# A change to a kernel

A Trainium2 kernel in raw Bass. Each change is traced through the code before it is run; then its result is given, and at the end why.

## The inputs

From the reference program:

~~~python
D_MODEL = 2048
BATCH = 1
SEQ = 256
DEPTH = 1
MEM_LEN = 256
NORM_EPS = 1e-6
SWA_Q_HEADS = 16
SWA_KV_HEADS = 4
SWA_HEAD_DIM = 64
SWA_WINDOW = 128
SWA_BLOCK = 128
SWA_Q_W = SWA_Q_HEADS * SWA_HEAD_DIM
SWA_KV_W = SWA_KV_HEADS * SWA_HEAD_DIM
RET_HEADS = 8
RET_HEAD_DIM = 128
RET_CHUNK = 128
RET_W = RET_HEADS * RET_HEAD_DIM
RET_ROPE_BASE = 10000.0
LRU_WIDTH = 1024
LRU_BLOCKS = 8
LRU_BLOCK_DIM = LRU_WIDTH // LRU_BLOCKS
LRU_CONV = 4
LRU_C = 8.0
N_BRANCH = 3
BRANCH_W = 1024
IN_SPLIT_SIZES = (SWA_Q_W, SWA_KV_W, SWA_KV_W,
                  RET_W, RET_W, RET_W, RET_W,
                  LRU_WIDTH, LRU_WIDTH,
                  D_MODEL, D_MODEL, D_MODEL)
IN_W = sum(IN_SPLIT_SIZES)
XATTN_HEADS = 4
XATTN_HEAD_DIM = D_MODEL // XATTN_HEADS
FFN_DIM = 5504
FFN_CONV = 3
kernel_name = "hybrid_swa_retention_rglru_convffn_trunk"
~~~

The reference program's inputs, by name, type and shape:

~~~text
x: float32 [1, 256, 2048]
mem: float32 [1, 256, 2048]
mem_norm_g: float32 [2048]
norm_mix_g: float32 [1, 2048]
w_in: float32 [1, 2048, 13824]
attn_sinks: float32 [1, 16]
lru_conv_w: float32 [1, 4, 1024]
lru_conv_b: float32 [1, 1024]
lru_wa: float32 [1, 8, 128, 128]
lru_ba: float32 [1, 1024]
lru_wx: float32 [1, 8, 128, 128]
lru_bx: float32 [1, 1024]
lru_lambda: float32 [1, 1024]
w_branch: float32 [1, 3, 1024, 2048]
w_out: float32 [1, 2048, 2048]
norm_xattn_g: float32 [1, 2048]
xattn_wq: float32 [1, 2048, 2048]
xattn_wkv: float32 [1, 2048, 4096]
xattn_wo: float32 [1, 2048, 2048]
norm_ffn_g: float32 [1, 2048]
ffn_w_up: float32 [1, 2048, 11008]
ffn_conv_w: float32 [1, 3, 5504]
ffn_conv_b: float32 [1, 5504]
ffn_w_down: float32 [1, 5504, 2048]
final_norm_g: float32 [2048]
~~~

## The kernel

This version passes the check below. Parts that the changes do not touch are left out, as marked.

~~~python
from contextlib import ExitStack
import numpy as np
import concourse.bass as bass
from concourse import mybir
P = 128
D = 2048
T = 256
KT = D // P
MEM = 256
EPS = 1e-6
BW = 1024
BT = BW // P
SWA_HEADS, SWA_KV, SWA_D = 16, 4, 64
RET_HEADS, RET_D = 8, 128
X_HEADS, X_D = 4, 512
F = 5504
FT = F // P
# ... lines 18 to 24 stand in the diff
G_VA = 1
G_RET = 8 * 8 // RING
G_BR = KT * 3 // RING
G_SQ = 4 * 8 // RING
G_UP = FT * 4 // RING
G0_VA = G_CH
G0_RET = G0_VA + G_VA
G0_BR = G0_RET + G_RET
# ... lines 33 to 35 left out
G0_V = G0_Q + G_SQ
G0_O = G0_V + G_SQ
# ... lines 38 to 41 left out
DOWN_ROWS = FT * P
V_MEM, V_MIX, V_X, V_FFN = 0, 16, 32, 48
# ... lines 44 to 54 left out
        self.eng, self.sem, self.n, self.off = eng, sem, 0, 0
# ... lines 56 to 61 left out
    def enter(self, i, per, first=0):
        self.start, self.per, self.first = self.n, per, first
# ... lines 64 to 68 left out
def trunk_kernel(nc, x_d, mem_d, stream_d, down_d, vecs_d, sinks_d, lru_w_d, final_g_d, consts_d, decay_d, out_d):
# ... lines 70 to 73 left out
    with ctx:
        def sb(name, shape, dt=f32):
            return ctx.enter_context(nc.sbuf_tensor(name, shape, dt))
        def sem(name):
            return ctx.enter_context(nc.semaphore(name))
        raw = sb("raw", [P, RING, UW])
        whi = sb("whi", [P, RING, UW], f32r)
        wlo = sb("wlo", [P, RING, UW], f32r)
        xT = sb("xT", [P, KT, 2 * T], f32r)
# ... lines 83 to 85 left out
        ss = sb("ss", [P, 5, 2, 4])
# ... lines 87 to 98 left out
        xr = at(0, "xr", [P, 2, D])
        xn = at(16, "xn", [P, 2, D])
        chT = at(32, "chT", [P, 26, T])
        va = at(58, "va", [P, 2, SWA_KV * SWA_D])
# ... lines 103 to 105 left out
        oaT = at(16, "oaT", [P, BT, 2 * T], f32r)
# ... lines 107 to 113 left out
        qkT = at(52, "qkT", [P, 2, 2 * T])
# ... lines 115 to 120 left out
        x1 = at(92, "x1", [P, 2, D])
# ... lines 122 to 133 left out
        junk = at(120, "junk", [P, 512])
        bank = [ctx.enter_context(nc.psum_tensor(f"bank{b}", [P, 512], f32)) for b in range(8)]
# ... lines 136 to 142 stand in the diff
        n_sq, n_xn, n_tr, n_hi, n_lo = (sem("norm_" + w) for w in ("sq", "xn", "tr", "hi", "lo"))
        l_xc, l_ps, l_sig, l_q, l_gelu, l_done = (sem("lru_" + w) for w in ("xc", "ps", "sig", "q", "gelu", "done"))
        r_prod = sem("ret_rope_prod")
        l_m, l_root, r_sg, r_stat, r_yn = (sem(w) for w in (
            "lru_m", "lru_root", "ret_silu_g", "ret_stat", "ret_yn"))
        lru_abs, lru_z, lru_consts = sem("lru_abs"), sem("lru_z"), sem("lru_consts")
        s_sc, s_max, s_exp, s_p, s_tr, s_pT, s_pv, s_hi, s_lo = (
            sem("swa_" + w) for w in ("sc", "max", "exp", "p", "tr", "pT", "pv", "hi", "lo"))
        r_rot, r_tr, r_qkT, r_sc, r_sT, r_y, r_silu, r_o, r_otr, r_hi, r_lo = (
            sem("ret_" + w) for w in ("rot", "tr", "qkT", "sc", "sT", "y", "silu", "o", "otr", "hi", "lo"))
        g_tanh, merged_done = sem("gate_tanh"), sem("merged_done")
        x_sc, x_max, x_exp, x_p, x_tr, x_pT, x_pv, x_hi, x_lo = (
            sem("xa_" + w) for w in ("sc", "max", "exp", "p", "tr", "pT", "pv", "hi", "lo"))
# ... lines 156 to 158 left out
        NORM = [(xr, xn, xT, V_MIX), (memr, memr, memT, V_MEM), (x1, x1n, xT, V_X), (x1, x2n, xT, V_FFN),
# ... lines 160 to 162 left out
        P_VA = 26
        P_RET = P_VA + 2
# ... lines 165 to 168 left out
        P_V = P_Q + KT
        P_O = P_V + 8
        P_UP = P_O + 8
        P_DOWN = P_UP + 2 * FT
        B_VA, B_RET, B_OUT, B_V, B_O, B_DOWN = 0, 1, 9, 13, 17, 21
# ... lines 174 to 178 left out
                    yield big, half, 1, 4 * big + 2, 2
# ... lines 180 to 185 stand in the diff
        @block.sync
# ... lines 187 to 192 stand in the diff
                for s in range(RING):
                    sp_eng.wait_ge(lo_ready, g * RING + (s + 1 - RING))
                    load(g, s)
            with sp_eng.Fori(0, DOWN_BLOCKS) as c:
                row = 0
                for u, k in enumerate(DOWN_K):
                    s = u % RING
                    sp_eng.wait_ge(lo_ready, c * len(DOWN_K) + (G0_DOWN * RING + u + 1 - RING))
                    src = down_d[bass.ds(c * DOWN_ROWS + row, k * P), :].rearrange("(p b) n -> p (b n)", p=P)
                    sp_eng.dma_start(raw[:, s, 0:512 * k], src).then_inc(raw_loaded[s], 16)
# ... lines 203 to 208 left out
        def _(pool):
# ... lines 210 to 213 left out
            for h in range(RET_HEADS):
# ... lines 215 to 229 left out
                pool.tensor_tensor(rot[:, h % 2, :, :, 64:P], rope_t[:, 2], rope_t[:, 3], ALU.add).then_inc(r_rot, 1)
# ... lines 231 to 234 left out
                pool.tensor_tensor(ret_y[:, h % 2, 1, :, :], ret_y[:, h % 2, 1, :, :], gate, ALU.add).then_inc(r_sg, 1)
            pool.wait_ge(r_lo, RET_HEADS)
            pool.dma_start(x1[:, :, :], x_d.rearrange("(t p) d -> p t d", p=P)).then_inc(x1_loaded, 16)
            pool.wait_ge(prod_free, P_OUT)
            pool.dma_start(memr[:, :, :], mem_d.rearrange("(t p) d -> p t d", p=P)).then_inc(mem_loaded, 16)
            pool.wait_ge(prod_free, P_UP)
            pool.dma_start(gfin[:, :], final_g_d[None, :].broadcast_to([P, D])).then_inc(gf_loaded, 16)
# ... lines 242 to 248 stand in the diff
                act.wait_ge(raw_loaded[s], (g + 1) * 16)
                if not first:
                    act.wait_ge(unit_used, g * RING + (s + 1 - RING))
                act.activation(whi[:, s, 0:width], raw[:, s, 0:width], ACT.Copy).then_inc(hi_ready, 1)
            def stage(g0, body_groups, iters, evac=None, first=0, side=None, after=None):
                def body(i):
                    for u in range(RING * body_groups):
                        if evac:
                            evac(i, u)
                        if side:
                            side(i * RING * body_groups + u)
                        hi_split(i * body_groups + (g0 + 1 + u // RING), u % RING)
                    if after:
                        after(i)
                if side or iters - first == 1:
                    for i in range(first, iters):
                        body(i)
# ... lines 266 to 279 stand in the diff
                for k in (2 * b, 2 * b + 1):
# ... lines 281 to 288 stand in the diff
            act.wait_ge(c_loaded, 32)
# ... lines 290 to 295 left out
            def lru_gates(n):
                tr, ti, a, th, y2 = (lru_t[:, n % 2, j, :] for j in (1, 2, 3, 4, 5))
                if n == 0:
                    act.wait_ge(lru_consts, 1)
                    act.wait_ge(prod_free, P_VA)
# ... lines 301 to 315 left out
            def swa_exp(n):
# ... lines 317 to 321 left out
                for j in range(tiles):
                    act.activation(swa_p[:, n % 2, j * w:(j + 1) * w], swa_s[:, n % 2, j * w:(j + 1) * w],
                                   ACT.Exp, bias=stat[:, 1, 4 * n + j:4 * n + j + 1],
                                   accum_out=stat[:, 2, 4 * n + j:4 * n + j + 1])
                act.activation(stat[:, 4, 4 * n:4 * n + tiles], stat[:, 3, 4 * n:4 * n + tiles],
                               ACT.Exp).then_inc(s_exp, 1)
            def swa_copy(n):
                act.wait_ge(s_tr, n + 1)
                if n >= 2:
                    act.wait_ge(s_pv, n - 1)
                act.activation(swa_pT[:, n % 2, :], bank[5][:, :], ACT.Copy).then_inc(s_pT, 1)
            def swa_hi(big):
                act.wait_ge(s_pv, 6 * big + 6)
                for j in range(2):
                    act.activation(oaT[:, 4 * big + 2 * j:4 * big + 2 * j + 2, 0:T],
# ... lines 337 to 353 stand in the diff
            stage(G0_RET, 2, 8, side=ret_side)
            def gate_evac(b):
                def evac(i, u):
                    if u % 3 == 1:
                        n = u // 3
                        act.wait_ge(unit_used, i * 12 + (RING * (G0_BR + G_BR * b) + u + 1))
                        act.wait_ge(prod_free, i * 8 + (P_BR + 2 * KT * b + 2 * n - 2))
# ... lines 361 to 388 stand in the diff
                        act.wait_ge(mem_loaded, 16)
                    squares(1, 2 * (u - 5))
                    squares(1, 2 * (u - 5) + 1)
# ... lines 392 to 394 left out
            def x1_side(u):
                if u < 4:
                    act.wait_ge(prod_free, P_K)
# ... lines 398 to 403 left out
            def x_exp_(h):
# ... lines 405 to 407 left out
                for t in range(2):
                    ins = act.activation(xp[:, h % 2, t * MEM:(t + 1) * MEM], bank[4][:, t * MEM:(t + 1) * MEM], ACT.Exp,
                                         scale=X_D ** -0.5, bias=stat[:, 1, 2 * h + t:2 * h + t + 1],
                                         accum_out=stat[:, 2, 2 * h + t:2 * h + t + 1])
                act.activation(stat[:, 4, 2 * h:2 * h + 2], stat[:, 1, 2 * h:2 * h + 2], ACT.Copy).then_inc(x_exp, 1)
            def x_hi_(h):
                for j in range(2):
                    act.wait_ge(x_pv, 2 * h + j + 1)
                    act.activation(xT[:, 4 * h + 2 * j:4 * h + 2 * j + 2, 0:T],
# ... lines 417 to 432 stand in the diff
                if u == 2:
                    act.wait_ge(prod_free, i * 2 + (P_UP + 1))
                    act.activation(ffn_t[:, 1, :], ffn_t[:, 0, :], ACT.Tanh, scale=0.5).then_inc(f_tanh, 1)
            stage(G0_UP, 1, FT, ffn_evac)
            def down_splits(c, last):
                for u in range(len(DOWN_K)):
# ... lines 439 to 448 stand in the diff
            def lo_split(g, s, width=UW):
                dve.wait_ge(hi_ready, g * RING + (s + 1))
                dve.tensor_tensor(wlo[:, s, 0:width], raw[:, s, 0:width], whi[:, s, 0:width].bitcast(f32),
                                  ALU.subtract).then_inc(lo_ready, 1)
            def stage(g0, body_groups, iters, evac=None, steps=0, first=0, side=None):
                def body(i):
                    for u in range(RING * body_groups):
                        if evac:
                            evac(i, u)
                        if side:
                            side(i * RING * body_groups + u)
                        lo_split(i * body_groups + (g0 + 1 + u // RING), u % RING)
                if side or iters - first == 1:
                    for i in range(first, iters):
                        body(i)
                else:
                    with dve.Fori(first, iters) as i:
                        step.enter(i, steps, first)
                        body(i)
                        step.leave(iters)
            def rsqrt(y, x, t):
                step.wait()
# ... lines 471 to 477 stand in the diff
                    step.did(dve.scalar_tensor_tensor(t, t, -0.5, x, ALU.mult, ALU.mult))
                    step.wait()
                    step.did(dve.scalar_tensor_tensor(y, t, 1.5, y, ALU.add, ALU.mult))
                step.wait()
            def norm_rstd(which):
                dve.wait_ge(n_sq, 8 * (which + 1))
# ... lines 484 to 487 left out
            def norm_scale(which, b):
                src, dst, _, _ = NORM[which]
# ... lines 490 to 493 left out
            def norm_lo(which, b):
                _, _, outT, g = NORM[which]
# ... lines 496 to 509 left out
            def copy_channels(g0, dest):
                def evac(i, u):
                    if u % 2 == 1:
                        dve.wait_ge(unit_used, i * 4 + (RING * g0 + u + 1))
                        out = dest(i, u // 2)
                        dve.tensor_copy(out, bank[u // 2][:, 0:T]).then_inc(prod_free, 1)
                return evac
            def wait_half(t, i, units, g0, b0):
                if t == 0:
# ... lines 519 to 531 stand in the diff
            s0, s1, s2, s3 = (sp[:, j, :] for j in range(4))
            dve.tensor_scalar(sp[:, 6, :], vecs[:, V_BA:V_BA + BT], 0.5, None, ALU.mult)
            dve.tensor_scalar(sp[:, 7, :], vecs[:, V_BX:V_BX + BT], 0.5, None, ALU.mult)
# ... lines 535 to 544 left out
            norm_scale(0, 2)
# ... lines 546 to 554 stand in the diff
            step.did(dve.reciprocal(s2, s2))
# ... lines 556 to 570 left out
            step.did(dve.tensor_tensor(s3, s3, s0, ALU.add))
# ... lines 572 to 577 stand in the diff
                if n >= 2:
                    dve.wait_ge(l_ps, n - 1)
                step.did(dve.tensor_scalar(xc, xin, w[3], vecs[:, V_CB + n:V_CB + n + 1], ALU.mult, ALU.add))
# ... lines 581 to 646 left out
            def swa_lo(big):
                for j in range(2):
                    dve.wait_ge(s_hi, 2 * big + j + 1)
                    tl = slice(4 * big + 2 * j, 4 * big + 2 * j + 2)
                    dve.tensor_tensor(oaT[:, tl, T:2 * T], bank[6 + j][:, :].rearrange("p (a b) -> p a b", a=2),
                                      oaT[:, tl, 0:T].bitcast(f32), ALU.subtract).then_inc(s_lo, 1)
            def swa_side(u):
                n = u // 4
                if n < len(SWA) and u % 4 == 0:
# ... lines 656 to 662 stand in the diff
                if n < BT and u % LRU_PERIOD == 0:
# ... lines 664 to 670 stand in the diff
            def ret_evac(i, u):
                if u == 7:
# ... lines 673 to 679 stand in the diff
                for t in range(2):
# ... lines 681 to 696 left out
                    dve.wait_ge(r_otr, h - 1)
# ... lines 698 to 716 stand in the diff
                    if u % 3 != 2:
                        return
                    n = u // 3
                    tile = bass.ds(i * 4 + n, 1)
                    tanh, term, total = (br_t[:, n % 2, j, :] for j in range(3))
                    mrg = merged[:, tile, :].rearrange("p a b -> p (a b)")
                    dve.wait_ge(g_tanh, i * 4 + (KT * b + n + 1))
                    dve.wait_ge(unit_used, i * 12 + (RING * (G0_BR + G_BR * b) + u + 1))
                    src = bank[(2 * n + 1) % 4][:, 0:T]
                    if b == 0:
                        dve.scalar_tensor_tensor(mrg, tanh, 1.0, src, ALU.add, ALU.mult).then_inc(prod_free, 2)
                        return
                    step.did(dve.scalar_tensor_tensor(term, tanh, 1.0, src, ALU.add, ALU.mult))
                    step.wait()
                    if b == 1:
                        dve.tensor_tensor(mrg, mrg, term, ALU.add).then_inc(prod_free, 2)
                        return
                    step.did(dve.tensor_tensor(total, mrg, term, ALU.add))
                    step.wait()
                    hi = mT[:, tile, 0:T].rearrange("p a b -> p (a b)")
                    lo = mT[:, tile, T:2 * T].rearrange("p a b -> p (a b)")
                    step.did(dve.tensor_scalar(hi, total, 0.5, None, ALU.mult))
                    step.wait()
# ... lines 740 to 754 stand in the diff
                if u == 8:
# ... lines 756 to 776 left out
            def x_lo_(h):
                for j in range(2):
                    dve.wait_ge(x_hi, 2 * h + j + 1)
                    tl = slice(4 * h + 2 * j, 4 * h + 2 * j + 2)
                    dve.tensor_tensor(xT[:, tl, T:2 * T], bank[6 + j][:, :].rearrange("p (a b) -> p a b", a=2),
                                      xT[:, tl, 0:T].bitcast(f32), ALU.subtract).then_inc(x_lo, 1)
            def x_side(u):
                h = u // 6
                cols = slice(2 * h, 2 * h + 2)
                if h < X_HEADS and u % 6 == 1:
                    dve.wait_ge(x_sc, h + 1)
                    step.did(dve.reduce_max(stat[:, 0, cols], bank[4][:, :].rearrange("p (a b) -> p a b", a=2), AX.X))
# ... lines 789 to 795 stand in the diff
                    for t in range(2):
                        part = xp[:, h % 2, t * MEM:(t + 1) * MEM]
                        ins = dve.tensor_scalar(part, part, stat[:, 3, 2 * h + t:2 * h + t + 1], None, ALU.mult)
# ... lines 799 to 808 stand in the diff
                if u == 1:
                    dve.wait_ge(unit_used, i * 4 + (RING * G0_UP + 2))
                    w = [vecs[:, bass.ds(i + (V_FW + FT * j), 1)] for j in range(3)]
                    step.did(dve.tensor_scalar(conv, bank[0][:, 0:T], w[2], vecs[:, bass.ds(i + V_FB, 1)],
# ... lines 813 to 817 left out
                    dve.scalar_tensor_tensor(conv[:, 2:], bank[0][:, 0:T - 2], w[0], conv[:, 2:],
                                             ALU.mult, ALU.add).then_inc(prod_free, 1)
                if u == 3:
# ... lines 821 to 824 left out
                    dve.scalar_tensor_tensor(full, gated, 0.5, bank[1][:, 0:T], ALU.mult, ALU.mult).then_inc(prod_free, 1)
                    dve.wait_ge(prod_free, i * 2 + (P_UP + 2))
# ... lines 827 to 834 left out
            def down(c, last):
                for u in range(len(DOWN_K)):
# ... lines 837 to 850 stand in the diff
                dve.scalar_tensor_tensor(x1[:, t, :], x1[:, t, :], rstd[:, 8 + t:9 + t], gfin[:, :],
                                         ALU.mult, ALU.mult).then_inc(out_ready, 1)
        @block.tensor
        def _(pe):
            def passes(out, w_stationary, hi_w, lo_w, hi_x, lo_x, start, stop):
                pairs = ((hi_w, hi_x), (hi_w, lo_x), (lo_w, hi_x)) if w_stationary else \
                        ((hi_x, hi_w), (hi_x, lo_w), (lo_x, hi_w))
                for n, (st, mv) in enumerate(pairs):
                    ins = pe.matmul(out, st, mv, start=start and n == 0, stop=stop and n == 2)
                return ins
            def channel_unit(g, s, X, k0, out, first, last):
                pe.wait_ge(lo_ready, g * RING + (s + 1))
                for b in range(UT):
                    c = slice(b * P, (b + 1) * P)
# ... lines 865 to 877 stand in the diff
                        ins.then_inc(half0_done, 1)
                    if first and t == 0:
                        yield
                ins.then_inc(unit_used, 1)
            def channel_stage(g0, p0, pairs, X, first=0, before=None):
                def body(i):
                    for j in range(2):
                        pe.wait_ge(prod_free, i * 2 + (p0 + j - 1))
                        for u in range(2):
                            if before:
                                before(4 * i + 2 * j + u)
                            channel_unit(i + g0, 2 * j + u, X, UT * u, bank[j], u == 0, u == 1)
                if before:
                    for i in range(first, pairs):
                        body(i)
# ... lines 893 to 915 stand in the diff
                if NB * which + b >= 4:
                    pe.wait_ge(n_lo, NB * which + b - 3)
# ... lines 918 to 922 left out
            pe.wait_ge(c_loaded, 32)
            for b in range(NB):
                norm_transpose(0, b)
            for j in range(2):
                for u in range(2):
                    if j == 0:
                        pe.wait_ge(n_lo, NB // 2 * (u + 1))
                    channel_unit(0, 2 * j + u, xT, UT * u, bank[j], u == 0, u == 1)
            with pe.Fori(1, P_VA // 2) as i:
                for j in range(2):
# ... lines 933 to 939 stand in the diff
                pe.wait_ge(l_xc, n + 1)
# ... lines 941 to 958 left out
            def swa_transpose(n):
                pe.wait_ge(s_p, n + 1)
                if n >= 1:
                    pe.wait_ge(s_pT, n)
                for j in range(4):
                    ins = pe.transpose(bank[5][:, j * P:(j + 1) * P], swa_p[:, n % 2, j * P:(j + 1) * P], ident)
                ins.then_inc(s_tr, 1)
            def swa_values(n):
                big, half, blk, tile0, tiles = SWA[n]
                pe.wait_ge(s_pT, n + 1)
                if n == 6:
                    pe.wait_ge(s_lo, 2)
                kv = 2 * big + half
                for j in range(tiles):
                    local = (tile0 + j) % 4
                    c = (local % 2) * T + blk * P
                    out = bank[6 + local // 2][64 * half:64 * half + 64, c:c + P]
                    nb = 4 // tiles
                    for kb in range(nb):
                        at_ = (j * nb + kb) * P
                        ins = pe.matmul(out, va[:, kb, kv * 64:(kv + 1) * 64], swa_pT[:, n % 2, at_:at_ + P],
                                        start=kb == 0, stop=kb == nb - 1)
                ins.then_inc(s_pv, 1)
# ... lines 982 to 992 stand in the diff
                    lru_product(n)
                if u >= SWA_FROM:
# ... lines 995 to 1002 stand in the diff
                    for t in range(2):
                        ins = pe.transpose(bank[7][:, t * P:(t + 1) * P], ret_y[:, (h - 1) % 2, 3, t, :], ident)
# ... lines 1005 to 1011 stand in the diff
                    for qk in range(2):
                        for t in range(2):
# ... lines 1014 to 1027 stand in the diff
                    v_ = ret[:, :, 2, h * P:(h + 1) * P]
                    pe.matmul(bank[6][:, 0:P], sT[:, h % 2, 0:P], v_[:, 0, :], start=True, stop=True)
                    pe.matmul(bank[6][:, P:T], sT[:, h % 2, P:T], v_[:, 0, :], start=True, stop=False)
                    pe.matmul(bank[6][:, P:T], sT[:, h % 2, T:T + P], v_[:, 1, :], start=False, stop=True).then_inc(r_y, 1)
            def branch_body(b, i, oT, before=None):
                for n in range(4):
                    p = i * 8 + (P_BR + 2 * KT * b + 2 * n)
                    g = i * 3 + (G0_BR + G_BR * b)
                    pe.wait_ge(prod_free, p - 2)
                    for j in range(3):
                        u = 3 * n + j
                        if before:
                            before(12 * i + u)
                        if j < 2:
                            channel_unit(g + u // RING, u % RING, xT, UT * j, bank[2 * n % 4], j == 0, j == 1)
                        else:
                            if before and i == 0 and n == 0:
                                pe.wait_ge(*((l_done, BT), (s_lo, 4))[b])
                            channel_unit(g + u // RING, u % RING, oT, 0, bank[(2 * n + 1) % 4], True, True)
            pe.wait_ge(prod_free, P_BR)
# ... lines 1048 to 1054 stand in the diff
            pe.wait_ge(prod_free, P_OUT)
            token_stage(G0_OUT, P_OUT, 4, mT, before=lambda u: norm_transpose(1, u - 11) if 11 <= u < 11 + NB else None)
# ... lines 1057 to 1061 left out
            def x_scores(h):
                if h == 0:
                    pe.wait_ge(prod_free, P_V)
# ... lines 1065 to 1081 left out
            def x_values(h):
                pe.wait_ge(x_pT, h + 1)
                pe.wait_ge(prod_free, P_V + 2 * h + 2)
# ... lines 1085 to 1093 left out
            def x_side(u):
# ... lines 1095 to 1101 stand in the diff
            token_stage(G0_V, P_V, 4, memT, before=x_side)
            def o_side(u):
                if u == 0:
                    pe.wait_ge(x_lo, 6)
                if u == 2:
# ... lines 1107 to 1114 stand in the diff
            channel_stage(G0_UP, P_UP, FT, xT)
            pe.wait_ge(act_whole, 1)
            token_stage(G0_DOWN, P_DOWN, DOWN_BLOCKS, actT, DOWN_K)
# ... lines 1118 to 1124 left out
def lay_out(a):
# ... lines 1126 to 1148 left out
    down = []
    w_down = a["ffn_w_down"][0].reshape(FT, P, DOWN_BLOCKS, 512)
    for c in range(DOWN_BLOCKS):
        k0 = 0
# ... lines 1153 to 1193 left out
~~~

## The check

Each version is built for the chip and then run in the instruction-level simulator with its race detector on. The run must end, and the outputs must be finite and agree with the reference within bounds. A version can fail by a data race, a semaphore race, a deadlock, NaN or inf, wrong values, a read of memory that it has not written, or a refusal by the build. The simulator fills memory that was never written with NaN and refuses most reads of bytes that still belong to an earlier tile. The race detector takes semaphore waits and drains, with what follows from them, as order. Queue order serves between TensorE's matmuls and transposes, except in the row-tile case below; on another engine it does not order a compute instruction's write after an earlier compute instruction's read, whatever the distance. It also counts as data races, when nothing orders them, two engines on one PSUM bank and 32-partition quadrant, reads included; two matmuls from different row tiles of one tiling mode into one bank and quadrant; and two Pool instructions in which different Q7 cores both read or both write the same 16 partitions, the cores being counted from each operand's start partition. A wait on an engine's compute instruction covers its earlier compute instructions. Most reads of SBUF or PSUM bytes last written under another tensor's name are refused, padding included.

## Change 1, to the kernel above

~~~diff
--- before.py
+++ after.py
@@ -18,7 +18,7 @@
 RING = 4
 UT = 8
 UW = UT * P
-DOWN_K = [2] * 19 + [1] * 5
+DOWN_K = [2] * 8 + [1] * 5 + [2] * 11
 assert sum(DOWN_K) == FT and len(DOWN_K) % RING == 0
 DOWN_BLOCKS = D // 512
 G_CH = 26 * 2 // RING
@@ -136,7 +136,8 @@
         raw_loaded = [sem(f"raw_loaded{s}") for s in range(RING)]
         hi_ready, lo_ready, unit_used = sem("hi_ready"), sem("lo_ready"), sem("unit_used")
         half0_done, prod_free = sem("half0_done"), sem("prod_free")
-        x_loaded, c_loaded, lruw_loaded, dec_loaded = sem("x_loaded"), sem("c_loaded"), sem("lruw_loaded"), sem("dec_loaded")
+        x_loaded = [sem(f"x_loaded{b}") for b in range(4)]
+        c_loaded, lruw_loaded, dec_loaded = sem("c_loaded"), sem("lruw_loaded"), sem("dec_loaded")
         sinks_loaded = sem("sinks_loaded")
         x1_loaded, mem_loaded, gf_loaded, stored = sem("x1_loaded"), sem("mem_loaded"), sem("gf_loaded"), sem("stored")
         dve_step, act_step = sem("dve_step"), sem("act_step")
@@ -180,6 +181,7 @@
         SWA = list(swa_groups())
         LRU_PERIOD = 7
         RET_PERIOD = 5
+        RET_FROM = 4
         SWA_FROM = 60
         def down_width(s):
             return DOWN_K[s] * 512
@@ -187,6 +189,9 @@
         def _(sp_eng):
             def load(g, s):
                 sp_eng.dma_start(raw[:, s, :], stream_d[bass.ds((g * RING + s) * P, P), :]).then_inc(raw_loaded[s], 16)
+            for b in range(4):
+                sp_eng.dma_start(xr[:, :, b * 512:(b + 1) * 512],
+                                 x_d[:, b * 512:(b + 1) * 512].rearrange("(t p) d -> p t d", p=P)).then_inc(x_loaded[b], 16)
             for s in range(RING):
                 load(0, s)
             with sp_eng.Fori(1, G0_DOWN) as g:
@@ -242,7 +247,6 @@
         @block.scalar
         def _(act):
             step = Steps(act, act_step)
-            act.dma_start(xr[:, :, :], x_d.rearrange("(t p) d -> p t d", p=P)).then_inc(x_loaded, 16)
             act.dma_start(vecs[:, :], vecs_d).then_inc(c_loaded, 16)
             act.dma_start(consts[:, :], consts_d).then_inc(c_loaded, 16)
             def hi_split(g, s, width=UW, first=False):
@@ -266,14 +270,14 @@
                 else:
                     with act.Fori(first, iters) as i:
                         body(i)
-            def squares(which, b, static=True):
+            def squares(which, b, p0=None):
                 for t in range(2):
-                    src = NORM[which][0][:, t, b * 512:(b + 1) * 512] if static else \
-                        NORM[which][0][:, t, bass.ds(b * 512, 512)]
-                    if not (static and which == 0 and b == 0 and t == 0):
+                    if p0 is not None:
+                        act.wait_ge(prod_free, b * 2 + (p0 + 1 + t))
+                    src = NORM[which][0][:, t, b * 512:(b + 1) * 512]
+                    if which or b or t:
                         act.wait_ge(n_sq, b * 2 + (8 * which + t))
-                    acc = ss[:, which, t, b:b + 1] if static else ss[:, which, t, bass.ds(b, 1)]
-                    act.activation(junk[:, :], src, ACT.Square, accum_out=acc).then_inc(n_sq, 1)
+                    act.activation(junk[:, :], src, ACT.Square, accum_out=ss[:, which, t, b:b + 1]).then_inc(n_sq, 1)
             def norm_hi(which, b):
                 _, _, outT, g = NORM[which]
                 act.wait_ge(n_tr, NB * which + b + 1)
@@ -281,8 +285,8 @@
                     ins = act.activation(outT[:, k, 0:T], bank[4 + b % 4][:, (k % 2) * T:(k % 2) * T + T],
                                          ACT.Copy, scale=vecs[:, g + k:g + k + 1])
                 ins.then_inc(n_hi, 1)
-            act.wait_ge(x_loaded, 16)
             for b in range(4):
+                act.wait_ge(x_loaded[b], 16)
                 squares(0, b)
             for s in range(RING):
                 hi_split(0, s, first=True)
@@ -337,17 +341,17 @@
                                    bank[6 + j][:, :].rearrange("p (a b) -> p a b", a=2), ACT.Copy).then_inc(s_hi, 1)
             def swa_side(u):
                 n = u // 4
-                if n < len(SWA) and u % 4 == 1:
+                if u % 4 == 0 and 1 <= n <= len(SWA):
+                    swa_copy(n - 1)
+                if u % 4 == 2 and n < len(SWA):
                     swa_exp(n)
-                if n < len(SWA) and u % 4 == 3:
-                    swa_copy(n)
-                if u in (24, 48):
+                if u in (25, 49):
                     swa_hi(u // 24 - 1)
             def ret_side(u):
                 n = u // LRU_PERIOD
                 if n < BT and u % LRU_PERIOD == 2:
                     lru_gates(n)
-                if n < BT and u % LRU_PERIOD == 4:
+                if n < BT and u % LRU_PERIOD == 5:
                     lru_root(n)
                 if u >= SWA_FROM:
                     swa_side(u - SWA_FROM)
@@ -361,28 +365,24 @@
                         act.activation(br_t[:, n % 2, 0, :], bank[2 * n % 4][:, 0:T], ACT.Tanh, scale=0.5).then_inc(g_tanh, 1)
                 return evac
             def retention_side(u):
-                h = u // RET_PERIOD
-                if h < RET_HEADS and u % RET_PERIOD == 0:
+                if u < 0:
+                    return
+                h, phase = u // RET_PERIOD, u % RET_PERIOD
+                if h < RET_HEADS and phase == 0:
+                    act.wait_ge(r_tr, h + 1)
+                    if h >= 2:
+                        act.wait_ge(r_sc, h - 1)
+                    act.activation(qkT[:, h % 2, :], bank[4][:, :], ACT.Copy).then_inc(r_qkT, 1)
                     if h >= 2:
                         act.wait_ge(r_o, h - 1)
                     act.activation(ret_y[:, h % 2, 0, :, :], ret[:, :, 3, h * P:(h + 1) * P],
                                    ACT.Tanh, scale=0.5).then_inc(r_silu, 1)
-                if 1 <= h <= RET_HEADS and u % RET_PERIOD == 1:
+                if 1 <= h <= RET_HEADS and phase == 1:
                     act.wait_ge(r_otr, h)
                     act.activation(obT[:, h - 1, 0:T], bank[7][:, 0:T], ACT.Copy, scale=0.5).then_inc(r_hi, 1)
-                if h < RET_HEADS and u % RET_PERIOD == 2:
-                    act.wait_ge(r_tr, h + 1)
-                    if h >= 2:
-                        act.wait_ge(r_sc, h - 1)
-                    act.activation(qkT[:, h % 2, :], bank[4][:, :], ACT.Copy).then_inc(r_qkT, 1)
             stage(G0_BR, 3, 4, gate_evac(0), side=lambda u: swa_side(u + 64 - SWA_FROM))
-            stage(G0_BR + G_BR, 3, 4, gate_evac(1), side=retention_side)
+            stage(G0_BR + G_BR, 3, 4, gate_evac(1), side=lambda u: retention_side(u - RET_FROM))
             stage(G0_BR + 2 * G_BR, 3, 4, gate_evac(2))
-            def residual_squares(which, p0, static):
-                def after(i):
-                    act.wait_ge(prod_free, i * 2 + (p0 + 2))
-                    squares(which, i, static)
-                return after
             def mem_side(u):
                 if u in (5, 6):
                     if u == 5:
@@ -417,16 +417,15 @@
                                    bank[6 + j][:, :].rearrange("p (a b) -> p a b", a=2), ACT.Copy).then_inc(x_hi, 1)
             def x_side(u):
                 h = u // 6
-                if h < X_HEADS and u % 6 == 2:
+                if h < X_HEADS and u % 6 == 3:
                     x_exp_(h)
-                if h < X_HEADS and u % 6 == 4:
+                if h < X_HEADS and u % 6 == 5:
                     act.wait_ge(x_tr, h + 1)
                     act.activation(xpT[:, h, :], bank[5][:, :], ACT.Copy).then_inc(x_pT, 1)
                 if u in (11, 19, 27):
                     x_hi_(u // 8 - 1)
             stage(G0_V, 2, 4, side=x_side)
-            stage(G0_O, 2, 1, side=lambda u: x_hi_(3) if u == 3 else None, after=residual_squares(3, P_O, True))
-            stage(G0_O, 2, 4, first=1, after=residual_squares(3, P_O, False))
+            stage(G0_O, 2, 4, side=lambda u: x_hi_(3) if u == 3 else None, after=lambda i: squares(3, i, P_O))
             for b in range(NB):
                 norm_hi(3, b)
             def ffn_evac(i, u):
@@ -439,10 +438,9 @@
                     nxt = (u + RING) % len(DOWN_K)
                     if not (last and u + RING >= len(DOWN_K)):
                         hi_split(c * G_DOWN + (G0_DOWN + 1 + u // RING), u % RING, down_width(nxt))
-                residual_squares(4, P_DOWN, last)(c)
-            with act.Fori(0, DOWN_BLOCKS - 1) as c:
-                down_splits(c, False)
-            down_splits(DOWN_BLOCKS - 1, True)
+                squares(4, c, P_DOWN)
+            for c in range(DOWN_BLOCKS):
+                down_splits(c, c == DOWN_BLOCKS - 1)
         @block.vector
         def _(dve):
             step = Steps(dve, dve_step)
@@ -471,7 +469,7 @@
                 step.did(dve.tensor_scalar(t.bitcast(i32), x.bitcast(i32), 1, None, ALU.logical_shift_right))
                 step.wait()
                 step.did(dve.tensor_scalar(y.bitcast(i32), t.bitcast(i32), -1, RSQRT_SEED, ALU.mult, ALU.add))
-                for _ in range(4):
+                for _ in range(3):
                     step.wait()
                     step.did(dve.tensor_tensor(t, y, y, ALU.mult))
                     step.wait()
@@ -519,13 +517,12 @@
                     dve.wait_ge(half0_done, i + (b0 + 1))
                 else:
                     dve.wait_ge(unit_used, i * units + (RING * g0 + units))
-            def copy_tokens(g0, b0, units, dest):
+            def copy_tokens(g0, b0, units, dest, width=512, pair=0):
                 def evac(i, u):
                     if u == units - 1:
                         for t in range(2):
                             wait_half(t, i, units, g0, b0)
-                            out, src = dest(i, t)
-                            dve.tensor_copy(out, src).then_inc(prod_free, 1)
+                            dve.tensor_copy(dest(i, t), bank[(2 * i + pair) % 4 + t][:, 0:width]).then_inc(prod_free, 1)
                 return evac
             dve.wait_ge(c_loaded, 32)
             lam = vecs[:, V_LAM:V_LAM + BT]
@@ -546,9 +543,9 @@
             norm_scale(0, 3)
             for b in range(NB):
                 norm_lo(0, b)
-            stage(0, 1, G_CH, copy_channels(0, lambda i, j: (
-                chT[:, bass.ds(i * 2 + j, 1), :].rearrange("p a b -> p (a b)"))))
-            stage(G0_VA, 1, 1, copy_tokens(G0_VA, B_VA, 4, lambda i, j: (va[:, j, :], bank[j][:, 0:T])))
+            def to_chT(i, j):
+                return chT[:, bass.ds(i * 2 + j, 1), :].rearrange("p a b -> p (a b)")
+            stage(0, 1, G_CH - 1, copy_channels(0, to_chT))
             dve.wait_ge(lru_z, 1)
             step.did(dve.tensor_scalar(s2, s1, 2.0, None, ALU.add))
             step.wait()
@@ -572,6 +569,8 @@
             step.wait()
             dve.tensor_scalar(sp[:, 5, :], s3, 4.0, None, ALU.mult)
             dve.tensor_scalar(sp[:, 4, :], s3, -4.0, None, ALU.mult).then_inc(lru_consts, 1)
+            stage(0, 1, G_CH, copy_channels(0, to_chT), first=G_CH - 1)
+            stage(G0_VA, 1, 1, copy_tokens(G0_VA, B_VA, 4, lambda i, t: va[:, t, :], T, 2))
             def lru_conv(n):
                 xc, xin = lru_t[:, n % 2, 0, :], chT[:, n, :]
                 w = [vecs[:, V_CW + BT * j + n:V_CW + BT * j + n + 1] for j in range(4)]
@@ -656,7 +655,7 @@
                     swa_mask(n)
                 if n < len(SWA) and u % 4 == 2:
                     swa_normalise(n)
-                if u in (25, 49):
+                if u in (26, 50):
                     swa_lo(u // 24 - 1)
             def ret_side(u):
                 n = u // LRU_PERIOD
@@ -664,7 +663,7 @@
                     lru_conv(n)
                 if n < BT and u % LRU_PERIOD == 3:
                     lru_input(n)
-                if n < BT and u % LRU_PERIOD == 5:
+                if n < BT and u % LRU_PERIOD == 6:
                     lru_scan(n)
                 if u >= SWA_FROM:
                     swa_side(u - SWA_FROM)
@@ -673,7 +672,7 @@
                     for t in range(2):
                         wait_half(t, i, 8, G0_RET, B_RET)
                         dve.tensor_copy(ret[:, t, i // 2, (i % 2) * 512:(i % 2) * 512 + 512],
-                                        bank[t][:, :]).then_inc(prod_free, 1)
+                                        bank[2 * (i % 2) + t][:, :]).then_inc(prod_free, 1)
             stage(G0_RET, 2, 8, ret_evac, side=ret_side)
             def ret_stats(h):
                 dve.wait_ge(r_y, h + 1)
@@ -698,19 +697,21 @@
                 dve.tensor_tensor(ret_y[:, h % 2, 3, :, :], ret_y[:, h % 2, 2, :, :], ret_y[:, h % 2, 1, :, :],
                                   ALU.mult).then_inc(r_o, 1)
             def retention_side(u):
-                h = u // RET_PERIOD
-                if 1 <= h <= RET_HEADS and u % RET_PERIOD == 2:
+                if u < 0:
+                    return
+                h, phase = u // RET_PERIOD, u % RET_PERIOD
+                if 1 <= h <= RET_HEADS and phase == 1:
                     dve.wait_ge(r_hi, h)
                     dve.scalar_tensor_tensor(obT[:, h - 1, T:2 * T], bank[7][:, 0:T], 0.5,
                                              obT[:, h - 1, 0:T].bitcast(f32), ALU.mult, ALU.subtract).then_inc(r_lo, 1)
-                if h < RET_HEADS and u % RET_PERIOD == 3:
+                if h < RET_HEADS and phase == 1:
                     if h == 0:
                         dve.wait_ge(dec_loaded, 16)
                     dve.wait_ge(r_sc, h + 1)
                     if h >= 2:
                         dve.wait_ge(r_y, h - 1)
                     dve.tensor_tensor(sT[:, h % 2, :], bank[5][:, 0:NDEC], decay[:, h, :], ALU.mult).then_inc(r_sT, 1)
-                if h < RET_HEADS and u % RET_PERIOD == 4:
+                if h < RET_HEADS and phase == 3:
                     ret_stats(h)
             def merge_evac(b):
                 def evac(i, u):
@@ -740,15 +741,15 @@
                     dve.scalar_tensor_tensor(lo, total, 0.5, hi.bitcast(f32), ALU.mult, ALU.subtract).then_inc(prod_free, 2)
                 return evac
             stage(G0_BR, 3, 4, merge_evac(0), side=lambda u: swa_side(u + 64 - SWA_FROM))
-            stage(G0_BR + G_BR, 3, 4, merge_evac(1), side=retention_side)
+            stage(G0_BR + G_BR, 3, 4, merge_evac(1), side=lambda u: retention_side(u - RET_FROM))
             stage(G0_BR + 2 * G_BR, 3, 4, merge_evac(2), 12)
             def add_tokens(g0, b0):
                 def evac(i, u):
                     if u == 7:
                         for t in range(2):
                             wait_half(t, i, 8, g0, b0)
-                            dst = x1[:, t, bass.ds(i * 512, 512)]
-                            dve.tensor_tensor(dst, dst, bank[t][:, :], ALU.add).then_inc(prod_free, 1)
+                            dst = x1[:, t, i * 512:(i + 1) * 512]
+                            dve.tensor_tensor(dst, dst, bank[2 * (i % 2) + t][:, :], ALU.add).then_inc(prod_free, 1)
                 return evac
             dve.wait_ge(x1_loaded, 16)
             def mem_side(u):
@@ -789,7 +790,7 @@
                     step.wait()
                     dve.tensor_scalar(stat[:, 1, cols], stat[:, 0, cols], -(X_D ** -0.5), None,
                                       ALU.mult).then_inc(x_max, 1)
-                if h < X_HEADS and u % 6 == 3:
+                if h < X_HEADS and u % 6 == 4:
                     dve.wait_ge(x_exp, h + 1)
                     step.did(dve.reciprocal(stat[:, 3, cols], stat[:, 2, cols]))
                     step.wait()
@@ -799,10 +800,9 @@
                     ins.then_inc(x_p, 1)
                 if u in (12, 20, 28):
                     x_lo_(u // 8 - 1)
-            stage(G0_V, 2, 4, copy_tokens(G0_V, B_V, 8, lambda i, j: (v[:, j, i * 512:(i + 1) * 512], bank[j][:, :])),
+            stage(G0_V, 2, 4, copy_tokens(G0_V, B_V, 8, lambda i, t: v[:, t, i * 512:(i + 1) * 512]),
                   side=x_side)
-            stage(G0_O, 2, 1, add_tokens(G0_O, B_O), side=lambda u: x_lo_(3) if u == 4 else None)
-            stage(G0_O, 2, 4, add_tokens(G0_O, B_O), first=1)
+            stage(G0_O, 2, 4, add_tokens(G0_O, B_O), side=lambda u: x_lo_(3) if u == 4 else None)
             norm_alone(3)
             def ffn_evac(i, u):
                 conv, tanh, gated, full = (ffn_t[:, j, :] for j in range(4))
@@ -837,14 +837,13 @@
                     if u == len(DOWN_K) - 1:
                         for t in range(2):
                             wait_half(t, c, len(DOWN_K), G0_DOWN, B_DOWN)
-                            dst = x1[:, t, c * 512:(c + 1) * 512] if last else x1[:, t, bass.ds(c * 512, 512)]
-                            dve.tensor_tensor(dst, dst, bank[t][:, :], ALU.add).then_inc(prod_free, 1)
+                            dst = x1[:, t, c * 512:(c + 1) * 512]
+                            dve.tensor_tensor(dst, dst, bank[2 * (c % 2) + t][:, :], ALU.add).then_inc(prod_free, 1)
                     nxt = (u + RING) % len(DOWN_K)
                     if not (last and u + RING >= len(DOWN_K)):
                         lo_split(c * G_DOWN + (G0_DOWN + 1 + u // RING), u % RING, down_width(nxt))
-            with dve.Fori(0, DOWN_BLOCKS - 1) as c:
-                down(c, False)
-            down(DOWN_BLOCKS - 1, True)
+            for c in range(DOWN_BLOCKS):
+                down(c, c == DOWN_BLOCKS - 1)
             norm_rstd(4)
             dve.wait_ge(gf_loaded, 16)
             for t in range(2):
@@ -865,13 +864,13 @@
                     ins = passes(out[:, 0:T], True, whi[:, s, c], wlo[:, s, c], X[:, k0 + b, 0:T], X[:, k0 + b, T:2 * T],
                                  first and b == 0, last and b == UT - 1)
                 ins.then_inc(unit_used, 1)
-            def token_unit(g, s, X, k0, nk, width, first, last):
+            def token_unit(g, s, X, k0, nk, width, first, last, pair):
                 pe.wait_ge(lo_ready, g * RING + (s + 1))
                 for t in range(2):
                     for b in range(nk):
                         c = slice(b * width, (b + 1) * width)
                         k = k0 + b
-                        ins = passes(bank[t][:, 0:width], False, whi[:, s, c], wlo[:, s, c],
+                        ins = passes(bank[pair + t][:, 0:width], False, whi[:, s, c], wlo[:, s, c],
                                      X[:, k, t * P:(t + 1) * P], X[:, k, T + t * P:T + (t + 1) * P],
                                      first and b == 0, last and b == nk - 1)
                     if last and t == 0:
@@ -893,23 +892,28 @@
                 else:
                     with pe.Fori(first, pairs) as i:
                         body(i)
-            def token_block(g, p, X, ks, width, before=None):
+            def token_block(g, p, X, ks, width, pair=0, before=None):
                 k0 = 0
-                pe.wait_ge(prod_free, p - 1)
+                pe.wait_ge(prod_free, p - 3)
                 for u, nk in enumerate(ks):
                     if before:
                         before(u)
-                    for _ in token_unit(g + u // RING, u % RING, X, k0, nk, width, u == 0, u == len(ks) - 1):
-                        pe.wait_ge(prod_free, p)
+                    for _ in token_unit(g + u // RING, u % RING, X, k0, nk, width, u == 0, u == len(ks) - 1,
+                                        pair):
+                        pe.wait_ge(prod_free, p - 2)
                     k0 += nk
             def token_stage(g0, p0, blocks, X, ks=(2,) * 8, width=512, first=0, before=None):
+                if p0 != P_RET:
+                    pe.wait_ge(prod_free, p0 + 2 * first)
                 if before:
                     for i in range(first, blocks):
-                        token_block(i * (len(ks) // RING) + g0, i * 2 + p0, X, ks, width,
+                        token_block(i * (len(ks) // RING) + g0, i * 2 + p0, X, ks, width, 2 * (i % 2),
                                     lambda u, i=i: before(i * len(ks) + u))
                 else:
-                    with pe.Fori(first, blocks) as i:
-                        token_block(i * (len(ks) // RING) + g0, i * 2 + p0, X, ks, width)
+                    with pe.Fori(first // 2, blocks // 2) as i:
+                        for j in range(2):
+                            token_block(i * (len(ks) // RING * 2) + (g0 + j * (len(ks) // RING)), i * 4 + (p0 + 2 * j),
+                                        X, ks, width, 2 * j)
             def norm_transpose(which, b):
                 _, xn_, _, _ = NORM[which]
                 pe.wait_ge(n_xn, 4 * which + b // 2 + 1)
@@ -933,7 +937,7 @@
                     pe.wait_ge(prod_free, i * 2 + (j - 1))
                     for u in range(2):
                         channel_unit(i, 2 * j + u, xT, UT * u, bank[j], u == 0, u == 1)
-            token_block(G0_VA, P_VA, xT, (4,) * 4, SWA_KV * SWA_D)
+            token_block(G0_VA, P_VA, xT, (4,) * 4, SWA_KV * SWA_D, 2)
             def lru_product(n):
                 if n == 0:
                     pe.wait_ge(lruw_loaded, 16)
@@ -982,11 +986,11 @@
             def swa_side(u):
                 n = u // 4
                 if u % 4 == 0 and 1 <= n <= len(SWA):
-                    swa_values(n - 1)
+                    swa_transpose(n - 1)
                 if u % 4 == 0 and n < len(SWA):
                     swa_scores(n)
-                if u % 4 == 3 and n < len(SWA):
-                    swa_transpose(n)
+                if u % 4 == 1 and 1 <= n <= len(SWA):
+                    swa_values(n - 1)
             def ret_side(u):
                 n = u // LRU_PERIOD
                 if n < BT and u % LRU_PERIOD == 2:
@@ -995,8 +999,10 @@
                     swa_side(u - SWA_FROM)
             token_stage(G0_RET, P_RET, 8, xT, before=ret_side)
             def retention_side(u):
-                h = u // RET_PERIOD
-                if 1 <= h <= RET_HEADS and u % RET_PERIOD == 1:
+                if u < 0:
+                    return
+                h, phase = u // RET_PERIOD, u % RET_PERIOD
+                if 1 <= h <= RET_HEADS and phase == 1:
                     pe.wait_ge(r_o, h)
                     if h >= 2:
                         pe.wait_ge(r_lo, h - 1)
@@ -1005,7 +1011,7 @@
                     ins.then_inc(r_otr, 1)
                 if h >= RET_HEADS:
                     return
-                if u % RET_PERIOD == 2:
+                if phase == 0:
                     pe.wait_ge(r_rot, 2 * h + 2)
                     if h >= 1:
                         pe.wait_ge(r_qkT, h)
@@ -1014,14 +1020,14 @@
                             c = qk * T + t * P
                             ins = pe.transpose(bank[4][:, c:c + P], rot[:, h % 2, qk, t, :], ident)
                     ins.then_inc(r_tr, 1)
-                if u % RET_PERIOD == 3:
+                if phase == 1:
                     pe.wait_ge(r_qkT, h + 1)
                     if h >= 1:
                         pe.wait_ge(r_sT, h)
                     q_, k_ = qkT[:, h % 2, 0:T], qkT[:, h % 2, T:2 * T]
                     pe.matmul(bank[5][:, 0:T], k_[:, 0:P], q_, start=True, stop=True)
                     pe.matmul(bank[5][:, T:T + P], k_[:, P:T], q_[:, P:T], start=True, stop=True).then_inc(r_sc, 1)
-                if u % RET_PERIOD == 4:
+                if phase == 3:
                     pe.wait_ge(r_sT, h + 1)
                     if h >= 1:
                         pe.wait_ge(r_o, h)
@@ -1048,7 +1054,7 @@
             for i in range(4):
                 branch_body(0, i, ocT, lambda u: swa_side(u + 64 - SWA_FROM))
             for i in range(4):
-                branch_body(1, i, oaT, retention_side)
+                branch_body(1, i, oaT, lambda u: retention_side(u - RET_FROM))
             pe.wait_ge(r_lo, RET_HEADS)
             with pe.Fori(0, 4) as i:
                 branch_body(2, i, obT)
@@ -1095,7 +1101,7 @@
                 h = u // 6
                 if h < X_HEADS and u % 6 == 1:
                     x_scores(h)
-                if h < X_HEADS and u % 6 == 4:
+                if h < X_HEADS and u % 6 == 5:
                     x_transpose(h)
                 if u in (10, 18, 26):
                     x_values(u // 8 - 1)
@@ -1107,8 +1113,8 @@
                     x_values(3)
                 if u == 6:
                     pe.wait_ge(x_lo, 8)
-            token_stage(G0_O, P_O, 1, xT, before=o_side)
-            token_stage(G0_O, P_O, 4, xT, first=1)
+            token_stage(G0_O, P_O, 2, xT, before=o_side)
+            token_stage(G0_O, P_O, 4, xT, first=2)
             for b in range(NB):
                 norm_transpose(3, b)
             pe.wait_ge(n_lo, 4 * NB)
~~~

### Trace

1. Hunks in order.
- `DOWN_K` becomes 8 twos, 5 ones, 11 twos.
- `x_loaded` becomes four semaphores; `xr` is loaded by four column DMAs on the sync queue.
- `RET_FROM = 4` is added.
- `squares` gets `p0` and waits per half; the Square of block `b` follows `x_loaded[b]`.
- SWA, LRU, retention and cross-attention phases move on scalar, vector and tensor.
- Residual squares run in unrolled loops for O and down.
- `rsqrt` makes three rounds, not four.
- `copy_tokens`, `ret_evac`, `add_tokens`, `down`, `token_unit`, `token_block` and `token_stage` alternate banks 0/1 with 2/3; VA uses 2/3; the waits become `p - 3` and `p - 2`.
- The LRU constants move before the last channel iteration.

2. `DOWN_K`: 16 + 5 + 22 = 43 = `FT`, length 24. The group split ahead by the UP stage has full width 1024, and entries 0 to 3 are all 2, so all of `raw` that it reads is loaded. Later units use `down_width(nxt)`, and `nxt` has the same parity of slot as the load, 512 or 1024 columns. Packing in `lay_out` beyond `for c in range(DOWN_BLOCKS)` is left out. The printed users all follow the list.

3. Loads of x. The scalar queue waits `x_loaded[b], 16` before reading columns b*512 to b*512+511, and each DMA has its own semaphore. The vector reads of `xr` follow `n_sq` at 8, which covers all four waits. Source and destination keep dim 0 as partition. Ordered.

4. `squares(3, i, P_O)`: with t=0 it waits P_O+2i+1, with t=1 P_O+2i+2, the values reached by the two adds of block i. `n_sq` goes from 24 to 32 through the waits `b * 2 + (8 * which + t)`, so `junk` is serial. For down, P_DOWN+2c+1+t does the same, ending at 40 for `norm_rstd(4)`. Can scalar stop the vector add? The add at u=7 (u=23 for down) needs only units whose splits were issued earlier. No cycle.

5. Bank pairs. Block i has p = p0+2i and shares its banks with block i-2, whose halves are copied at p-3 and p-2. Those are the two waits. First trips:
- VA: p=26, banks 2 and 3, which no printed earlier product uses.
- RET block 0: p=28, waits 25 and 26. Bank 0's last channel product is number 25, bank 1's is 26. Both are covered.
- RET block 1: p=30, waits 27 and 28, the two VA copies.
- Other stages first wait `p0 + 2 * first`, so all earlier products are out.

In O, the second call has first=2: it waits P_O+4, then `Fori(1, 2)` gives groups g0+4 and g0+6 and p of P_O+4 and P_O+6. Down gives groups g0+12i+6j, which equals c*6. Readers use `2 * (i % 2) + t`; RET, V and O have a side, so i is an integer, and down is unrolled. The OUT stage call on vector is left out; its `mem_side` implies the same form.

6. Stage exits. UP's channel body waits P_UP-1 before bank 0, while the uncopied part of O block 3 sits in bank 3. Bank 0 was freed with block 2. Different banks do not collide; the Trainium skill's PSUM page makes bank and quadrant the unit. Does any LRU product use bank 2 or 3 during RET? Those lines are left out, so nothing is concluded from them.

7. LRU constants. Vector runs channel iterations 0 to 11, waits `lru_z`, computes, then runs iteration 12. Can tensor and scalar get stuck meanwhile? Group 12 is split in iteration 11, and `prod_free` is 24; tensor's i=12 waits 23 and 24, so units 48 to 51 complete. Scalar can finish its own iteration 12, since raw group 13 needs only `lo_ready` of group 12. Scalar stalls only in the VA body, where group 14 needs the missing split of group 13. So an `lru_z` issued anywhere before scalar's VA body is harmless; the issuing line is left out. `lru_consts` still precedes `lru_gates(0)` at RET u=2. The last call has first=12 and iters=13, hence static, splitting group 13.

8. LRU phases: conv 0, product 2, gates 2, input 3, root 5, scan 6. The last scan is at 55, below 60. The order on each engine is kept.

9. SWA. Tensor at 4n: transpose(n-1) waits `s_p` n, made at vector 4n-2 after scalar exp 4n-2; then scores(n); values(n-1) at 4n+1 waits `s_pT` n from scalar 4n. A scalar evacuation at the same unit waits for unit 4n itself, which tensor finishes before 4n+1. Bank 5 is guarded by `s_pT`. values(5) at 25, scalar hi at 25, vector lo at 26, values(6) at 29 waiting `s_lo` 2: consistent. Last: transpose(11) at 48, values at 49, hi 49, lo 50; branch 0 reaches argument 51.

10. Retention, U = 5h+4. Tensor transpose(h) waits `r_qkT` h; scalar copies bank 4 and does tanh. At U+1 tensor waits `r_o` h, transposes to bank 7, then waits `r_qkT` h+1 and `r_sT` h for bank 5. Vector at U+1 does lo, then sT; at U+3 tensor writes bank 6 after `r_sT` h+1 and `r_o` h, and vector takes stats.
Does tanh after the copy starve Pool? Rotation h follows gate h-1, which needs `r_silu` h from the preceding head's U. No cycle.
Bank 7 waits `r_lo` h-1. Banks 6 and 7 are free of SWA because branch 1 waits `s_lo` 4 at unit 2, before U=4. The last head's phase 1 is at 45, below 48.

11. Cross-attention: scores and max at 6h+1, exp 6h+3, normalise 6h+4, transpose and copy 6h+5. Each waits on an earlier unit or on tensor's side before the same unit. x_values(0) at 10 needs the copy of 5; at 18, that of 11; at 26, that of 17. x_values(3) in O needs the copy of 23. Order on scalar and vector is unchanged.

12. `rsqrt` with three rounds: a bit-shift seed errs by some percent; Newton squares it, giving about 2e-3, 5e-6, then fp32 rounding. The fixed-step loop `merge_evac(2), 12` does not contain it, so its count stands.

13. Reads by vector of its own results: x1 after O is ordered by `n_sq` 32, chT for the convolution by the prod_free, unit_used, hi_ready chain, x1 at the end by `n_sq` 40.

14. No printed line fails. The riskiest new access is tensor writing banks 2 and 3 while vector empties 0 and 1; `pe.wait_ge(prod_free, p - 3)` and `p - 2` close it. Left open by omitted lines are, among others, the packing of `down`, the place of `lru_z` and the LRU product's banks. The forecast is that it passes.

Verdict before the run: it passes the check (chance of passing: 77 in 100).

### Result

The version passed the check.

## Why change 1 passed

A near version failed with a data race:

~~~text
PsumBankConflict: PSUM bank conflict (core 0): PE WRITE(bank0) and the earlier DVE READ(bank0) both use PSUM bank 0, partitions 0-31, and nothing orders them: the earlier instruction is DVE instruction #146 and engine PE is only synchronized with DVE instructions through #145.
Prior Instruction I-2628 : DVE TensorCopy wait:S[unit_used]>=50 out=[dt.float32@chT_set+6144:[[6656, 128], [1, 256]]] in=[dt.float32@bank0_set:[[512, 128], [1, 256]]]  update:S[prod_free]++1
[cut]
~~~

From that version to this one (the hunks that bear on the fault; 5 others are left out):

~~~diff
--- before.py
+++ after.py
@@ -524,10 +518,10 @@
                 else:
                     dve.wait_ge(unit_used, i * units + (RING * g0 + units))
-            def copy_tokens(g0, b0, units, dest, width=512):
+            def copy_tokens(g0, b0, units, dest, width=512, pair=0):
                 def evac(i, u):
                     if u == units - 1:
                         for t in range(2):
                             wait_half(t, i, units, g0, b0)
-                            dve.tensor_copy(dest(i, t), bank[2 * (i % 2) + t][:, 0:width]).then_inc(prod_free, 1)
+                            dve.tensor_copy(dest(i, t), bank[(2 * i + pair) % 4 + t][:, 0:width]).then_inc(prod_free, 1)
                 return evac
             dve.wait_ge(c_loaded, 32)
@@ -577,5 +571,5 @@
             dve.tensor_scalar(sp[:, 4, :], s3, -4.0, None, ALU.mult).then_inc(lru_consts, 1)
             stage(0, 1, G_CH, copy_channels(0, to_chT), first=G_CH - 1)
-            stage(G0_VA, 1, 1, copy_tokens(G0_VA, B_VA, 4, lambda i, t: va[:, t, :], T))
+            stage(G0_VA, 1, 1, copy_tokens(G0_VA, B_VA, 4, lambda i, t: va[:, t, :], T, 2))
             def lru_conv(n):
                 xc, xin = lru_t[:, n % 2, 0, :], chT[:, n, :]
@@ -943,5 +938,5 @@
                     for u in range(2):
                         channel_unit(i, 2 * j + u, xT, UT * u, bank[j], u == 0, u == 1)
-            token_block(G0_VA, P_VA, xT, (4,) * 4, SWA_KV * SWA_D)
+            token_block(G0_VA, P_VA, xT, (4,) * 4, SWA_KV * SWA_D, 2)
             def lru_product(n):
                 if n == 0:
~~~

The easiest break is the handover from the last channel products to VA. `token_block` waits `p - 3` and `p - 2`; at VA `p` is 26, so 23 and 24. Banks 0 and 1 last hold products 25 and 26, so these waits protect VA only if it writes other banks. The argument `SWA_KV * SWA_D, 2` sends it to banks 2 and 3, and `copy_tokens` follows with `(2 * i + pair) % 4 + t`. RET block 0, at `p` 28, then waits 25 and 26 before banks 0 and 1; block 1, at 30, waits 27 and 28, the VA copies.

The near version lacks that argument, so VA writes banks 0 and 1 under the same 23 and 24. Its message names the copy at `unit_used` 50 into chT offset 6144, which is tile 24, product 25, from bank0. The write is likely VA's first matmul; #145 is likely the `lo_split` of group 13, slot 0, which PE's wait for `lo_ready` 53 covers, while the copy follows it.

The deciding rule, one engine at a time per bank and quadrant unless ordered, is in the check, the message and the Trainium skill's PSUM page.

On a chip. No chip run of this version is shown, and a pass in the simulator leaves that open.

The trace in hindsight. Step 5 decided it: VA on banks 2 and 3, RET block 0 waiting 25 and 26, block 1 waiting 27 and 28; all three recount correctly. Step 14 is false for VA where it says of `p - 3` and `p - 2` "close it": there they reach only 23 and 24, below products 25 and 26, and the near version raced with those same waits. The `pair` argument 2 closes VA. The other recounted numbers hold, among them P_O+4 and P_O+6, down's 6c, the last scan at 55, the last head's phase at 45 and the rounded Newton errors. The pass settles for the simulator the doubts resting on omitted lines: `down` packing in step 2, the LRU product's banks in step 6, the place of `lru_z` in step 7.

To carry over. When token blocks start alternating between two PSUM bank pairs and their waits are loosened by one block, check at each stage entry which earlier product last used the pair, and that the loosened count, or a separate wait at the stage's entry such as `p0 + 2 * first`, reaches that product's copy.
